# SBUF placement of two output/residual tiles in a two-half hybrid pool and attention layer

A Trainium2 kernel in raw Bass, reviewed for correctness before it was run.

## The reference

~~~python
import jax, jax.numpy as jnp
from jax import lax
import numpy as np
D_MODEL = 2048
BATCH = 1
SEQ = 1024
DEPTH = 1
CHUNK = 64
N_META = 16
D_MIX = D_MODEL
POOL_WIDTH = D_MIX // 2
POOL_WINDOWS = (2, 4, 8, 16)
POOL_GROUP = POOL_WIDTH // len(POOL_WINDOWS)
ATTN_WIDTH = D_MIX - POOL_WIDTH
HEAD_DIM = 64
N_Q_HEADS = ATTN_WIDTH // HEAD_DIM
N_KV_HEADS = max(1, N_Q_HEADS // 8)
GQA_GROUP = N_Q_HEADS // N_KV_HEADS
KV_WIDTH = N_KV_HEADS * HEAD_DIM
WINDOW = 128
WINDOW_CHUNKS = WINDOW // CHUNK
EPS = 1e-6
NEG_INF = -1e30
IN_COLS = 2 * POOL_WIDTH + ATTN_WIDTH + 2 * KV_WIDTH + ATTN_WIDTH
SPLITS = [POOL_WIDTH,
          2 * POOL_WIDTH,
          2 * POOL_WIDTH + ATTN_WIDTH,
          2 * POOL_WIDTH + ATTN_WIDTH + KV_WIDTH,
          2 * POOL_WIDTH + ATTN_WIDTH + 2 * KV_WIDTH]
kernel_name = "hymba_pool_swa_sink_hybrid"
def _rmsnorm(x, g):
    xf = x.astype(jnp.float32)
    y = xf * lax.rsqrt(jnp.mean(xf * xf, axis=-1, keepdims=True) + EPS)
    return (y * g.astype(jnp.float32)).astype(x.dtype)
def _multiscale_pool(v, pool_w, pool_scale):
    b, l, c = v.shape
    vf = v.astype(jnp.float32)
    cs = jnp.cumsum(vf, axis=1)
    t = jnp.arange(l)
    outs = []
    for gi, w in enumerate(POOL_WINDOWS):
        sl = slice(gi * POOL_GROUP, (gi + 1) * POOL_GROUP)
        cg = cs[..., sl]
        lower = jnp.pad(cg, ((0, 0), (w, 0), (0, 0)))[:, :l]
        cnt = jnp.minimum(t + 1, w).astype(jnp.float32)[None, :, None]
        outs.append((cg - lower) / cnt - vf[..., sl])
    d = jnp.stack(outs, axis=2)
    mixed = jnp.einsum('blgc,gcd->blgd', d, pool_w.astype(jnp.float32))
    return (mixed.reshape(b, l, c) * pool_scale.astype(jnp.float32)).astype(v.dtype)
def _gqa_sink_attend(q, k, v, mask, sinks):
    s = jnp.einsum('bcqhgd,bckhd->bchgqk', q.astype(jnp.float32),
                   k.astype(jnp.float32)) * (HEAD_DIM ** -0.5)
    s = jnp.where(mask[None, :, None, None, None, :], s, NEG_INF)
    sink = jnp.broadcast_to(sinks.astype(jnp.float32)[None, None, :, :, None, None],
                            s.shape[:-1] + (1,))
    p = jax.nn.softmax(jnp.concatenate([s, sink], axis=-1), axis=-1)[..., :-1]
    o = jnp.einsum('bchgqk,bckhd->bcqhgd', p, v.astype(jnp.float32))
    return o.astype(q.dtype)
def _attention_branch(q, k, v, q_norm_g, k_norm_g, sinks):
    b, l, _ = q.shape
    s_len = l - N_META
    n_chunks = s_len // CHUNK
    q = _rmsnorm(q.reshape(b, l, N_KV_HEADS, GQA_GROUP, HEAD_DIM), q_norm_g)
    k = _rmsnorm(k.reshape(b, l, N_KV_HEADS, HEAD_DIM), k_norm_g)
    v = v.reshape(b, l, N_KV_HEADS, HEAD_DIM)
    sk = sinks.reshape(N_KV_HEADS, GQA_GROUP)
    o_meta = _gqa_sink_attend(q[:, None, :N_META], k[:, None, :N_META], v[:, None, :N_META],
                              jnp.ones((1, N_META), dtype=bool), sk)
    qc = q[:, N_META:].reshape(b, n_chunks, CHUNK, N_KV_HEADS, GQA_GROUP, HEAD_DIM)
    def band(t):
        meta = jnp.broadcast_to(t[:, None, :N_META], (b, n_chunks, N_META) + t.shape[2:])
        chunks = t[:, N_META:].reshape(b, n_chunks, CHUNK, N_KV_HEADS, HEAD_DIM)
        parts = [meta]
        for off in range(WINDOW_CHUNKS - 1, 0, -1):
            parts.append(jnp.pad(chunks, ((0, 0), (off, 0), (0, 0), (0, 0), (0, 0)))[:, :n_chunks])
        parts.append(chunks)
        return jnp.concatenate(parts, axis=2)
    cidx = jnp.arange(n_chunks)[:, None]
    mask_parts = [jnp.ones((n_chunks, N_META), dtype=bool)]
    for off in range(WINDOW_CHUNKS - 1, 0, -1):
        mask_parts.append(jnp.broadcast_to(cidx >= off, (n_chunks, CHUNK)))
    mask_parts.append(jnp.ones((n_chunks, CHUNK), dtype=bool))
    mask = jnp.concatenate(mask_parts, axis=1)
    o_real = _gqa_sink_attend(qc, band(k), band(v), mask, sk)
    return jnp.concatenate([o_meta.reshape(b, N_META, ATTN_WIDTH),
                            o_real.reshape(b, s_len, ATTN_WIDTH)], axis=1)
def setup_inputs(seed: int = 0) -> dict:
    key = jax.random.key(seed)
    ks = jax.random.split(key, 10)
    f32 = jnp.float32
    x = jax.random.normal(ks[0], (BATCH, SEQ, D_MODEL), f32)
    meta_tokens = jax.random.normal(ks[1], (N_META, D_MODEL), f32)
    norm_g = 1.0 + 0.02 * jax.random.normal(ks[2], (DEPTH, D_MODEL), f32)
    w_in = jax.random.normal(ks[3], (DEPTH, D_MODEL, IN_COLS), f32) * D_MODEL ** -0.5
    pool_w = jax.random.normal(ks[4], (DEPTH, len(POOL_WINDOWS), POOL_GROUP, POOL_GROUP), f32) * POOL_GROUP ** -0.5
    pool_scale = 1.0 + 0.02 * jax.random.normal(ks[5], (DEPTH, POOL_WIDTH), f32)
    q_norm_g = 1.0 + 0.02 * jax.random.normal(ks[6], (DEPTH, HEAD_DIM), f32)
    k_norm_g = 1.0 + 0.02 * jax.random.normal(ks[7], (DEPTH, HEAD_DIM), f32)
    sinks = 0.5 * jax.random.normal(ks[8], (DEPTH, N_Q_HEADS), f32)
    w_out = jax.random.normal(ks[9], (DEPTH, D_MIX, D_MODEL), f32) * D_MIX ** -0.5
    return {"x": x, "meta_tokens": meta_tokens, "norm_g": norm_g, "w_in": w_in,
            "pool_w": pool_w, "pool_scale": pool_scale, "q_norm_g": q_norm_g,
            "k_norm_g": k_norm_g, "sinks": sinks, "w_out": w_out}
def reference(x, meta_tokens, norm_g, w_in, pool_w, pool_scale, q_norm_g, k_norm_g, sinks, w_out):
    b, _, d = x.shape
    meta = jnp.broadcast_to(meta_tokens[None].astype(x.dtype), (b, N_META, d))
    h = jnp.concatenate([meta, x], axis=1)
    for layer in range(DEPTH):
        hn = _rmsnorm(h, norm_g[layer])
        proj = hn @ w_in[layer]
        pv, pg, q, k, v, ag = jnp.split(proj, SPLITS, axis=-1)
        pool_out = _multiscale_pool(pv, pool_w[layer], pool_scale[layer])
        attn_out = _attention_branch(q, k, v, q_norm_g[layer], k_norm_g[layer], sinks[layer])
        mixed = jnp.concatenate([jax.nn.silu(pg) * pool_out,
                                 jax.nn.silu(ag) * attn_out], axis=-1)
        h = h + mixed @ w_out[layer]
    return h[:, N_META:]
_drawn_inputs = setup_inputs
def setup_inputs(seed=0):
    import zlib
    import numpy as np
    out = dict(_drawn_inputs(seed))
    spreads = {}
    factors = {'meta_tokens': 2.816,
     'norm_g': 5.44,
     'pool_scale': 7.857,
     'q_norm_g': 8.0,
     'k_norm_g': 8.0,
     'sinks': 8.0}
    for name, (base, spread) in spreads.items():
        noise = np.random.default_rng([zlib.crc32(name.encode()), seed]).standard_normal(out[name].shape)
        drawn = base * np.exp(spread * noise) if base else spread * noise
        out[name] = __import__('jax').numpy.asarray(drawn.astype(out[name].dtype))
    for name, factor in factors.items():
        out[name] = (out[name] * factor).astype(out[name].dtype)
    return out
~~~

## The kernel before

This version passed the check below.

Parts that the change does not touch are left out, as marked.

~~~python
from contextlib import ExitStack
import concourse.bass as bass
from concourse import mybir
P = 128
D = 2048
KT = D // P
META = 16
SEQ = 1024
HALF = 512
HALVES = SEQ // HALF
COLS = META + HALF
SUB = COLS // 2
SPANS = ((slice(0, SUB), slice(SUB, COLS)), (slice(META, COLS),))
SPANS_BY = (0, 2, 3)
CHUNK = 64
NCH = HALF // CHUNK
HD = 64
PAIRS = 8
KVH = 2
GROUPS = 4
QUAD = 4
BAND = META + CHUNK
KEYS = BAND + CHUNK
EPS = 1e-6
MASKED = -1e30
ONE = 1
QB_FREE = 4
YB_FREE = 4
BLK = 512
TILE_BLKS = 4
RAW = 4
SPLIT = 4
LEAD = 3
KV_BLKS = 2 * TILE_BLKS
Q_BLKS = PAIRS * TILE_BLKS
G_BLKS = 6 * TILE_BLKS
IN_BLKS = KV_BLKS + Q_BLKS + GROUPS * G_BLKS
OB = D // BLK
OUT_BLKS = OB * KT
NBLK = IN_BLKS + OUT_BLKS
ROWT = HALF // P
XG = 4
X_LOAD, RES_LOAD = 6, 10
X_AT = (10, 9)
K_ORDER = [0, 1, 2, 3, 4, 5, 8, 9, 10, 11, 12, 13, 6, 7, 14, 15]
UNITS = 4
FIRST_SPLITS = {2: 2, 5: 3, 7: 4, 11: 5, 15: 6}
C_ID, C_BLK, C_MASK = 0, 128, 256
C_INVW = C_MASK + KEYS
C_EPS = C_INVW + GROUPS
C_N = C_EPS + 1
V_SCALE, V_SINK, V_GQ, V_GK, V_G = 0, 8, 16, 17, 18
V_N = V_G + KT
def hymba_layer(nc, xcat, norm_g, w_in, w_out, pool_w, vecs, consts, out):
    f32, f32r, bf16 = mybir.dt.float32, mybir.dt.float32r, mybir.dt.bfloat16
    ACT = mybir.ActivationFunctionType
    ALU = mybir.AluOpType
    AX = mybir.AxisListType
    ctx = ExitStack()
    with ctx:
        def sb(name, shape, dt=f32):
            return ctx.enter_context(nc.sbuf_tensor(name, shape, dt))
        def sem(name):
            return ctx.enter_context(nc.semaphore(name))
        act_h = sb("act_h", [P, KT, COLS], f32r)
        act_l = sb("act_l", [P, KT, COLS], f32r)
        mixed = sb("mixed", [P, KT, HALF])
        raw = sb("raw", [P, RAW, BLK])
        wh = sb("wh", [P, SPLIT, BLK], f32r)
        wl = sb("wl", [P, SPLIT, BLK], f32r)
        kT = sb("kT", [P, CHUNK + HALF])
        vT = sb("vT", [P, CHUNK + HALF])
        k_meta = sb("k_meta", [P, META])
        v_meta = sb("v_meta", [P, META])
        pv_last = sb("pv_last", [P, PAIRS, META])
        cst = sb("cst", [P, C_N])
        vec = sb("vec", [P, V_N])
        gq8 = sb("gq8", [P, 1])
        junk = sb("junk", [P, D], bf16)
        xss = sb("xss", [P, 5])
        xsd = sb("xsd", [P, 5])
        xrs = sb("xrs", [P, 5])
        band_h = sb("band_h", [P, KVH, (NCH + 1) * BAND], f32r)
        band_x = sb("band_x", [P, KVH, (NCH + 1) * BAND], f32r)
        v_s = sb("v_s", [P, NCH, 2, HD], f32r)
        mix_x = sb("mix_x", [P, 2, BLK], f32r)
        vm = sb("vm", [96, 2, HD], f32r)
        pm = sb("pm", [96, QUAD * P], f32r)
        qs = sb("qs", [P, QUAD, 2, CHUNK], f32r)
        o_part = sb("o_part", [HD, BLK])
        pt = sb("pt", [P, QUAD, 2, P], f32r)
        d_h = sb("d_h", [P, 2, HALF], f32r)
        d_l = sb("d_l", [P, 2, HALF], f32r)
        pw_h = sb("pw_h", [P, BLK], f32r)
        pw_l = sb("pw_l", [P, BLK], f32r)
        pnm = sb("pnm", [P, QUAD, P // QUAD])
        smax = sb("smax", [P, QUAD])
        nmax = sb("nmax", [P, QUAD])
        den = sb("den", [P, QUAD])
        esink = sb("esink", [P, QUAD])
        dtot = sb("dtot", [P, QUAD])
        rden = sb("rden", [P, QUAD])
        scr = sb("scr", [P, 7168])
        x_t = [scr[:, 0:D], scr[:, D:2 * D]]
        x_first = [mixed[:, 4 * r:4 * r + 4, :].rearrange("p k c -> p (k c)") for r in range(ROWT)]
        x_meta = x_t[1][0:META, :]
        meta_sq = x_t[0][0:META, :]
        meta_g = scr[:, 0:KT * META].rearrange("p (k c) -> p k c", c=META)
        g_row = scr[:, 2 * D:3 * D]
        res2 = sb("res2", [P, 2, BLK])
        y = [scr[:, 3 * D:3 * D + BLK], scr[:, 3 * D + BLK:3 * D + 2 * BLK], res2[:, 0, :], res2[:, 1, :]]
        mix_h = [band_h[:, 0, 0:BLK], band_h[:, 1, 0:BLK],
                 v_s[:, 0:4, :, :].rearrange("p c a d -> p (c a d)"),
                 v_s[:, 4:8, :, :].rearrange("p c a d -> p (c a d)")]
        mix_l = [band_x[:, 0, 0:BLK], band_x[:, 1, 0:BLK], mix_x[:, 0, :], mix_x[:, 1, :]]
        k_sq, k_rs = scr[:, 0:528], scr[:, 528:1056]
        q_sq = [scr[:, 1056:1568], scr[:, 1568:2080]]
        k_sqh = d_h[:, :, :].rearrange("p j c -> p (j c)")[:, 0:COLS]
        k_sql = d_l[:, :, :].rearrange("p j c -> p (j c)")[:, 0:COLS]
        q_sqh = [d_h[:, 0, :], d_h[:, 1, :]]
        q_sql = [d_l[:, 0, :], d_l[:, 1, :]]
        ones_r = pw_h[:, 0:P]
        q_rs = [scr[:, 2080:2592], scr[:, 2592:3104]]
        prob = scr[:, 0:QUAD * KEYS].rearrange("p (c k) -> p c k", c=QUAD)
        pn = scr[:, 576:1088]
        gate = [scr[:, 1088 + HALF * n:1088 + HALF * (n + 1)] for n in range(4)]
        pv = [scr[:, 3136:3664], scr[:, 3664:4192]]
        v_all = scr[:, 4192:5216].rearrange("p (c n) -> p c n", c=NCH)
        psum_w = [scr[:, 5216:5744], scr[:, 5744:6272]]
        pw_raw = scr[:, 6272:6784]
        vm_all = scr[0:META, 6784:6912]
        o_sum = scr[:, 6912:7168]
        R = [ctx.enter_context(nc.psum_tensor(f"R{i}", [P, BLK], f32)) for i in range(3)]
        S = ctx.enter_context(nc.psum_tensor("S", [P, 2, BLK], f32))
        PT = ctx.enter_context(nc.psum_tensor("PT", [P, BLK], f32))
        OP = ctx.enter_context(nc.psum_tensor("OP", [P, 2, BLK], f32))
        O, PM = OP[:, 0, :], OP[:, 1, :]
        KB, VB = ((R[0], R[1]), (R[1],)), ((R[2], O), (R[2],))
        PVB = (((R[2], R[0]), (R[1], R[2])), ((R[2],), (R[1],)))
        OV = OP[:, :, :].rearrange("p b (c s n) -> p (b c) s n", c=2, s=2)
        FB = [S[:, 0, :], S[:, 1, :], PT[:, :], PM[:, :]]
        QB = [R[0], O, R[1], R[2]]
        YB = [R[0][:, :], S[:, 0, :], S[:, 1, :], O]
        XB = [R[1][:, :], R[2][:, :], PT[:, :], PM]
        ident = cst[:, C_ID:C_ID + P]
        s_cst = sem("s_cst")
        s_g = sem("s_g")
        s_xf = [sem(f"s_xf{r}") for r in range(ROWT + 1)]
        s_xg = sem("s_xg")
        s_x = [sem(f"s_x{i}") for i in range(2)]
        s_raw = [sem(f"s_raw{i}") for i in range(RAW)]
        s_pw = sem("s_pw")
        s_res = [sem(f"s_res{i}") for i in range(ROWT)]
        s_out = [sem(f"s_out{i}") for i in range(ROWT)]
        s_last = sem("s_last")
        s_free = sem("s_free")
        s_init = sem("s_init")
        s_gq = sem("s_gq")
        s_ones = sem("s_ones")
        s_table = sem("s_table")
        s_wh = sem("s_wh")
        s_wl = sem("s_wl")
        s_blk = sem("s_blk")
        s_xsq = sem("s_xsq")
        s_xmm = sem("s_xmm")
        s_xm = sem("s_xm")
        s_xsd = sem("s_xsd")
        s_xrs = sem("s_xrs")
        s_xn = sem("s_xn")
        s_xt = sem("s_xt")
        s_xh = sem("s_xh")
        s_xl = sem("s_xl")
        s_ksq = sem("s_ksq")
        s_ksl = sem("s_ksl")
        s_kss = sem("s_kss")
        s_ksd = sem("s_ksd")
        s_krs = sem("s_krs")
        s_kn = sem("s_kn")
        s_kd = sem("s_kd")
        s_kbh = sem("s_kbh")
        s_kbl = sem("s_kbl")
        s_vT = sem("s_vT")
        s_vt = sem("s_vt")
        s_va = sem("s_va")
        s_vh = sem("s_vh")
        s_vl = sem("s_vl")
        s_qsq = sem("s_qsq")
        s_qsl = sem("s_qsl")
        s_qss = sem("s_qss")
        s_qsd = sem("s_qsd")
        s_qrs = sem("s_qrs")
        s_qn = sem("s_qn")
        s_qdh = sem("s_qdh")
        s_qdl = sem("s_qdl")
        s_s = sem("s_s")
        s_mx = sem("s_mx")
        s_nm = sem("s_nm")
        s_ex = sem("s_ex")
        s_dt = sem("s_dt")
        s_rd = sem("s_rd")
        s_pn = sem("s_pn")
        s_tp = sem("s_tp")
        s_ph = sem("s_ph")
        s_pl = sem("s_pl")
        s_o = sem("s_o")
        s_ol = sem("s_ol")
        s_oa = sem("s_oa")
        s_oe = sem("s_oe")
        s_ge = [sem(f"s_ge{n}") for n in range(4)]
        s_ga = sem("s_ga")
        s_gr = sem("s_gr")
        s_gt = [sem(f"s_gt{n}") for n in range(4)]
        s_pve = sem("s_pve")
        s_add = sem("s_add")
        s_sum = sem("s_sum")
        s_d = sem("s_d")
        s_dh = sem("s_dh")
        s_dl = sem("s_dl")
        s_pwh = sem("s_pwh")
        s_pwl = sem("s_pwl")
        s_mix = sem("s_mix")
        s_me = sem("s_me")
        s_mh = sem("s_mh")
        s_ml = sem("s_ml")
        s_y = sem("s_y")
        s_ye = sem("s_ye")
        from_one = [s_me, s_wl, s_pwl, s_d, s_blk, s_kbl, s_o, s_s, s_oe, s_dl, s_mix, s_tp,
                    s_ex, s_pl, s_pve, *s_gt, s_free]
        block = ctx.enter_context(nc.Block())
        def product_done(eng, h, n):
            eng.wait_ge(s_blk, ONE + h * NBLK + n + TILE_BLKS)
        def span_banks(h, banks):
            return [(bank[:, 0:c.stop - c.start], c) for bank, c in zip(banks, SPANS[h])]
        def own_part(bank, c):
            lo = max(c.start, META)
            return bank[:, lo - c.start:], slice(lo - META, c.stop - META)
        @block.sync
        def _(sp):
            def load_block(n, slot, src, free=True):
                if free:
                    sp.wait_ge(s_wl, ONE + n - RAW + 1)
                sp.dma_start(raw[:, slot, :], src).then_inc(s_raw[slot], 16)
            sp.dma_start(x_meta, xcat[0:META, :]).then_inc(s_xf[ROWT], 16)
            sp.dma_start(x_first[0], xcat[META:META + P, :]).then_inc(s_xf[0], 16)
            sp.dma_start(cst[:, :], consts).then_inc(s_cst, 16)
            sp.dma_start(vec[:, :], vecs).then_inc(s_cst, 16)
            for r in range(1, ROWT):
                sp.dma_start(x_first[r], xcat[META + P * r:META + P * (r + 1), :]).then_inc(s_xf[r], 16)
            for n in range(RAW):
                load_block(n, n, w_in[n, :, :], free=False)
            for h in range(HALVES):
                h0 = h * NBLK
                for n in range(RAW if h == 0 else 0, KV_BLKS):
                    load_block(h0 + n, n % RAW, w_in[n, :, :])
                with sp.Fori(0, PAIRS) as j:
                    for b in range(TILE_BLKS):
                        n = KV_BLKS + j * TILE_BLKS + b
                        load_block(h0 + n, b % RAW, w_in[n, :, :])
                sp.wait_ge(s_free, ONE + h * OB * ROWT)
                with sp.Fori(0, GROUPS) as g:
                    sp.wait_ge(s_pwl, ONE + h * GROUPS + g)
                    sp.dma_start(pw_raw.rearrange("p (a c) -> p a c", a=2),
                                 pool_w[g, :, :].rearrange("(a p) c -> p a c", p=P)).then_inc(s_pw, 16)
                    for b in range(G_BLKS):
                        n = KV_BLKS + Q_BLKS + g * G_BLKS + b
                        load_block(h0 + n, b % RAW, w_in[n, :, :])
                def out_loads(nb, frames):
                    for k in range(KT):
                        kk = K_ORDER[k]
                        load_block(h0 + IN_BLKS + nb * KT + k, k % RAW,
                                   w_out[kk * P:(kk + 1) * P, bass.ds(nb * BLK, BLK)])
                        if k == X_LOAD and frames is not None:
                            sp.wait_ge(s_me, ONE + (h + 1) * 2 * GROUPS)
                            sp.wait_ge(s_xt, 1 + XG * (ROWT - 1 + nb))
                        if X_LOAD <= k < X_LOAD + OB and frames is not None:
                            cols = slice((k - X_LOAD) * BLK, (k - X_LOAD + 1) * BLK)
                            sp.dma_start(x_t[frames][:, cols],
                                         xcat[bass.ds(HALF + META + P * nb, P), cols]).then_inc(s_x[frames], 16)
                        if k == RES_LOAD:
                            sp.wait_ge(s_me, ONE + (h + 1) * 2 * GROUPS)
                            sp.wait_ge(s_free, ONE + (h * OB + nb) * ROWT)
                        if RES_LOAD <= k < RES_LOAD + ROWT:
                            r = k - RES_LOAD
                            sp.dma_start(y[r], xcat[h * HALF + META + P * r:h * HALF + META + P * (r + 1),
                                                    bass.ds(nb * BLK, BLK)]).then_inc(s_res[r], 16)
                if h == 0:
                    with sp.Fori(0, 2) as i:
                        for v in range(2):
                            nb = i * 2 + v
                            out_loads(nb, v)
                else:
                    with sp.Fori(0, OB) as nb:
                        out_loads(nb, None)
            for r in range(ROWT):
                sp.wait_ge(s_ye, YB_FREE + (HALVES * OB - 1) * ROWT + r + 1)
                sp.dma_start(out[SEQ - HALF + P * r:SEQ - HALF + P * (r + 1), (OB - 1) * BLK:], y[r]).then_inc(s_last, 16)
            sp.wait_ge(s_last, 16 * ROWT)
        @block.gpsimd
        def _(pool):
            for first in from_one:
                pool.sem_inc(first, ONE)
            pool.sem_inc(s_qn, QB_FREE)
            pool.sem_inc(s_ye, YB_FREE)
            pool.memset(kT[:, :], 0.0).then_inc(s_init, 1)
            pool.memset(vT[:, :], 0.0).then_inc(s_init, 1)
            pool.memset(vm[:, :, :].bitcast(f32), 0.0).then_inc(s_init, 1)
            pool.memset(pm[:, :].bitcast(f32), 0.0).then_inc(s_init, 1)
            pool.memset(pnm[:, :, :], 0.0).then_inc(s_init, 1)
            chained = 0
            for h in range(HALVES):
                for g in range(GROUPS):
# ... lines 312 to 328 left out
                if h == 0:
                    pool.wait_ge(s_me, ONE + 2 * GROUPS)
                    pool.dma_start(g_row, norm_g.partition_broadcast(P)).then_inc(s_g, 16)
                with pool.Fori(0, OB - h) as nb:
                    for r in range(ROWT):
                        pool.wait_ge(s_ye, YB_FREE + (h * OB + nb) * ROWT + r + 1)
                        pool.dma_start(out[h * HALF + P * r:h * HALF + P * (r + 1), bass.ds(nb * BLK, BLK)],
                                       y[r]).then_inc(s_out[r], 16)
                    for r in range(ROWT):
# ... lines 338 to 342 left out
        def _(act):
# ... lines 344 to 387 left out
            for h in range(HALVES):
                h4 = h * NBLK // RAW
                if h:
                    copy(kT[:, 0:CHUNK], kT[:, HALF:HALF + CHUNK]).then_inc(s_kd, 1)
                    copy(vT[:, 0:CHUNK], vT[:, HALF:HALF + CHUNK])
                act.wait_ge(s_mix, ONE + h * GROUPS * 2)
                copy(ones_r, cst[:, C_BLK:C_BLK + P]).then_inc(s_ones, 1)
# ... lines 395 to 474 left out
                def group(g):
                    G = h * GROUPS + g
# ... lines 477 to 524 left out
                    def d_high(jj):
                        act.wait_ge(s_d, ONE + G * 2 + jj + 1)
                        act.wait_ge(s_mix, ONE + G * 2)
                        copy(d_h[:, jj, :], pv[jj][:, META:COLS]).then_inc(s_dh, 1)
                    def pw_high():
                        act.wait_ge(s_pw, 16 * (G + 1))
# ... lines 531 to 550 left out
                    for s in range(G_BLKS + 1):
# ... lines 552 to 557 left out
                        for f, *a in todo[s]:
                            f(*a)
                with act.Fori(0, 2) as g:
                    group(g)
                act.wait_ge(s_qn, QB_FREE + (h + 1) * PAIRS)
# ... lines 563 to 582 left out
                else:
                    with act.Fori(0, OB - 1) as nb:
                        out_splits(nb, None, False)
                    out_splits(OB - 1, None, True)
        @block.vector
        def _(dve):
# ... lines 589 to 640 left out
            for h in range(HALVES):
# ... lines 642 to 708 left out
                def mix_out(g, jj, bank):
                    G = h * GROUPS + g
# ... lines 711 to 716 left out
                def group(g):
                    G = h * GROUPS + g
# ... lines 719 to 790 left out
                    def d_low(jj):
                        dve.wait_ge(s_dh, G * 2 + jj + 1)
                        sub(d_l[:, jj, :], pv[jj][:, META:COLS], d_h[:, jj, :]).then_inc(s_dl, 1)
                    def pw_low():
                        dve.wait_ge(s_pwh, G + 1)
# ... lines 796 to 819 left out
                    for s in range(G_BLKS + 1):
                        if s < G_BLKS:
                            split_low(n4, s + LEAD)
                        for f, *a in todo[s]:
                            f(*a)
                with dve.Fori(0, 2) as g:
                    group(g)
                group(2)
# ... lines 828 to 858 left out
                else:
                    out_splits(0, None, False)
                    with dve.Fori(1, OB - 1) as nb:
                        out_splits(nb, None, False)
                    out_splits(OB - 1, None, True)
        @block.tensor
        def _(pe):
# ... lines 866 to 914 left out
            for h in range(HALVES):
# ... lines 916 to 964 left out
                def group(g, e, late):
                    G = h * GROUPS + g
# ... lines 967 to 1038 left out
                    for jj, bank in enumerate((PT, R[2])):
                        for a in range(2):
                            w = slice(a * 256 + jj * P, a * 256 + (jj + 1) * P)
                            mm(bank[:, :], pw_h[:, w], d_h[:, a, :], start=(a == 0), stop=False)
                            mm(bank[:, :], pw_h[:, w], d_l[:, a, :], start=False, stop=False)
                            last = mm(bank[:, :], pw_l[:, w], d_h[:, a, :], start=False, stop=(a == 1))
                        last.then_inc(s_mix, 1)
                group(0, 0, True)
                group(1, 0, False)
                with pe.Fori(2, GROUPS) as g:
                    group(g, 1, False)
                def project(nb, frames):
# ... lines 1051 to 1077 left out
                if h == 0:
                    with pe.Fori(0, 2) as i:
                        for v in range(2):
                            project(i * 2 + v, v)
                else:
                    with pe.Fori(0, OB) as nb:
                        project(nb, None)
def _block_layout(w_in):
    import numpy as np
    tiles = [24, 25] + list(range(16, 24))
    for g in range(GROUPS):
        tiles += [26 + 2 * g, 27 + 2 * g, 2 * g, 2 * g + 1, 8 + 2 * g, 9 + 2 * g]
    w = w_in.reshape(4, 4, P, -1, P)
    w = w[:, :, :, tiles, :].transpose(3, 0, 2, 1, 4)
    return np.ascontiguousarray(w).reshape(len(tiles) * 4, P, BLK)
def _constants():
    import numpy as np
    c = np.zeros((P, C_N), np.float32)
    c[:, C_ID:C_ID + P] = np.eye(P)
# ... lines 1097 to 1102 left out
def kernel(x, meta_tokens, norm_g, w_in, pool_w, pool_scale, q_norm_g, k_norm_g, sinks, w_out):
    import numpy as np
    import concourse.bacc as bacc
    from concourse.bass_utils import run_bass_kernel_spmd
    a = lambda t: np.asarray(t)
    vecs = np.concatenate([
        a(pool_scale)[0].reshape(PAIRS, P).T,
        np.repeat(a(sinks)[0].reshape(PAIRS, 2).T, HD, axis=0),
        np.tile(a(q_norm_g)[0], 2)[:, None],
        np.tile(a(k_norm_g)[0], 2)[:, None],
# ... lines 1113 to 1124 left out
    args = [nc.dram_tensor(n, v.shape, mybir.dt.from_np(v.dtype), kind="ExternalInput").ap()
            for n, v in arrays.items()]
    out = nc.dram_tensor("out", (SEQ, D), mybir.dt.float32, kind="ExternalOutput").ap()
# ... lines 1128 to 1131 left out
~~~

## The change

The change saves 4 KiB per partition by dropping the dedicated `res2` buffer. The tensor `d_h` is allocated and its context closed at once, so that the new `y23`, which has the same size, takes the same bytes; `y[2]` and `y[3]` are views of `y23`. `d_h` holds rounded squares and pooled differences in the projection and group phases, while the `y` tiles serve the output projection, so the two uses fall in different phases of each half.

~~~diff
--- before.py
+++ after.py
@@ -88,9 +88,11 @@
         pm = sb("pm", [96, QUAD * P], f32r)
         qs = sb("qs", [P, QUAD, 2, CHUNK], f32r)
         o_part = sb("o_part", [HD, BLK])
         pt = sb("pt", [P, QUAD, 2, P], f32r)
-        d_h = sb("d_h", [P, 2, HALF], f32r)
+        with nc.sbuf_tensor("d_h", [P, 2, HALF], f32r) as d_h:
+            pass
+        y23 = sb("y23", [P, 2, BLK])
         d_l = sb("d_l", [P, 2, HALF], f32r)
         pw_h = sb("pw_h", [P, BLK], f32r)
         pw_l = sb("pw_l", [P, BLK], f32r)
         pnm = sb("pnm", [P, QUAD, P // QUAD])
@@ -106,10 +108,9 @@
         x_meta = x_t[1][0:META, :]
         meta_sq = x_t[0][0:META, :]
         meta_g = scr[:, 0:KT * META].rearrange("p (k c) -> p k c", c=META)
         g_row = scr[:, 2 * D:3 * D]
-        res2 = sb("res2", [P, 2, BLK])
-        y = [scr[:, 3 * D:3 * D + BLK], scr[:, 3 * D + BLK:3 * D + 2 * BLK], res2[:, 0, :], res2[:, 1, :]]
+        y = [scr[:, 3 * D:3 * D + BLK], scr[:, 3 * D + BLK:3 * D + 2 * BLK], y23[:, 0, :], y23[:, 1, :]]
         mix_h = [band_h[:, 0, 0:BLK], band_h[:, 1, 0:BLK],
                  v_s[:, 0:4, :, :].rearrange("p c a d -> p (c a d)"),
                  v_s[:, 4:8, :, :].rearrange("p c a d -> p (c a d)")]
         mix_l = [band_x[:, 0, 0:BLK], band_x[:, 1, 0:BLK], mix_x[:, 0, :], mix_x[:, 1, :]]
~~~

## The check

The check is the build for the chip, then a run in the instruction-level simulator with its race detector on. The run must end, and the outputs must be finite and agree with the reference within bounds. The ways it can end:

A. it passes
B. a data race: two accesses to the same memory (SBUF, PSUM or DRAM) that nothing orders, a PSUM bank conflict among them
C. a semaphore race: a wait that different increments can meet, or an increment or clear that is not ordered with a wait and can change what the wait sees
D. deadlock or hang: instructions wait on each other for ever, whether the build finds the cycle, the simulator stops, or the run times out
E. NaN or inf turns up in an output or on the way
F. wrong values: finite, but they differ from the reference by more than the check allows
G. a read of memory that was never written or still holds another tile's data, or an access out of bounds
H. the build refuses the kernel: no space, an operand or instruction that the hardware rules do not allow, or a check of the builder such as low-precision accumulation
I. the chip stops the program with an error

## The review, before the run

**What now overlaps.** `d_h` is [128, 2, 512] f32r, 4096 bytes per partition, and `y23` is [128, 2, 512] f32, also 4096. If the closed context returns its space, `y[2]` lies on `d_h[:, 0, :]` and `y[3]` on `d_h[:, 1, :]`. `k_sqh` (528 columns, so all of `y[2]` and 16 columns of `y[3]`) and both `q_sqh` tiles are views of the same bytes. No semaphore or wait changes, so each change of owner must already be ordered.

**d_h to y within a half: safe.**
- The residual load `sp.dma_start(y[r], xcat[...])` follows `sp.wait_ge(s_me, ONE + (h + 1) * 2 * GROUPS)`.
- For h = 0 that is 9: one initial increment plus eight `mix_out` results.
- `mix_out` needs `s_mix`, raised by the last matmul that reads `d_h` for each jj. `d_low` reads `d_h` before `s_dl`, ahead of those matmuls.
- The K and Q readers of these bytes come earlier in the same half.

**y to y across nb: safe.** The load at `RES_LOAD` waits `s_free >= ONE + (h * OB + nb) * ROWT`, so the previous block's four stores have drained. The counts are unchanged.

**y to d_h across the half boundary: least trusted.**
- In half 0 the last users of `y[2]` and `y[3]` are the GpSimd-queue stores for nb = 3, `pool.dma_start(out[...], y[r]).then_inc(s_out[r], 16)`.
- Their completion is known only from `s_out[2]`, `s_out[3]` reaching 64, or from `s_free` reaching 1 + 4*4 = 17.
- The next writer of the bytes is the high split of the squared K in half 1, through `k_sqh`, followed by `q_sqh`.

Tracing who waits for 17:
- SP waits `s_free >= ONE + h * OB * ROWT` only after the eight KV block loads and the whole Q loop have been issued. It guards `pw_raw` and the group weights.
- The last `s_free` wait in half 0's `out_loads` is for nb = 3. It asks for 1 + 12 = 13, which covers the stores of nb 0 to 2 only.
- KV loads in half 1 wait only on `s_wl`, that is, on raw slots being split.
- ACT enters half 1 with two copies and `act.wait_ge(s_mix, ONE + h * GROUPS * 2)`. That proves the old matmul readers of `d_h` and `pw_h` are done. It says nothing of the stores that now read the same bytes.
- The pool queue's own drain precedes its half-1 group work, but K and Q do not need that work.

`s_ye` can order the vector-side additions into `y`. It is also what releases the store, so it does not show that the store has finished reading.

The old layout explains the missing wait. `y[0]` and `y[1]` sit at `scr` 6144:7168 and overlap `psum_w[1]`, `pw_raw`, `vm_all` and `o_sum`. Apart from the meta values, these look like group-phase buffers that SP's late `s_free` wait would cover. `k_sq`, `k_rs`, `q_sq` and `q_rs` end at 3104, clear of `y`. `res2` was private, so the K and Q squares had no cause to wait for output stores. Part of the ACT K code is left out, but nothing in the old layout called for such a wait there.

The K product takes dozens of matmuls, so a store would usually finish first and the values would probably be right. That is timing and not ordering, and a race detector should report the store's read against the `k_sqh` write.

**Other points.**
- Half 1's own `y` stores are followed by no `d_h` write, and SP waits on `s_last`.
- Space falls by 4 KiB. Shapes match, and the later frees unwind in order.
- f32r operands are still written through the f32r tensor `d_h`, so the rounding check should see the same producers.
- Each phase writes its bytes before reading them, so NaN fill should not surface.
- No semaphore count changes, so no new deadlock or semaphore race is visible.
- A builder that refuses use of `d_h` after its context closes is a small risk.

Chances: A 7%, B 85%, C 1%, D 1%, E 0.5%, F 1.5%, G 1.5%, H 2%, I 0.5%.

Forecast: B

## The result

The version failed with a data race.

~~~text
RaceCondition: Single-core race (core 0)
WRITE(d_h) without proper synchronization with prior op READ(y23) that updates s_out2 to 64, but this WRITE only waited on s_out2 >= 48. The prior op is SDMA packets on SWDGE queue 0 (qPoolDynamic) engines 0,1,2,3,4,5,6,7,8,9,10,11,12,13,14,15 (#15 on engine 0).
Prior Instruction I-1323 :  PL DMACopy out=[dt.float32@out_set:R[Pool_tmp_1321][[2048, 128], [1, 512]], R64[Pool_bcreg1_lo:Pool_bcreg1_hi]] in=[dt.float32@y23_set:[[1024, 128], [1, 512]], R64[Pool_bcreg1_lo:Pool_bcreg1_hi]] queue=qPoolDynamic mode=Copy oob_is_err=True cce_op=AluOpType.bypass single_packet=False ant_dge_precooked=False  update:S[s_out2]+=16
Current Instruction I-2923 : ACT Activation out=[dt.float32r@d_h_set+16:[[1024, 128], [1, 512]]] in=[dt.float32@R1_set:[[512, 128], [1, 512]], 0, 1, 0] func=ActivationFunctionType.Square  update:S[s_ksq]++1
~~~

## Why

**The lines.** The change closes `d_h` as soon as it is made (`with nc.sbuf_tensor("d_h", [P, 2, HALF], f32r) as d_h:` then `pass`) and then allocates `y23` at the same size. The tool reports a conflict between a write to `d_h` and a read of `y23`, so the two share bytes. `y[2]` is now `y23[:, 0, :]`. `k_sqh` is still the flat view of `d_h`, columns 0:528.

**The earlier access.** The prior instruction is a GpSimd-queue store that reads `y23` from offset 0, 512 columns, so it reads `y[2]`. It takes `s_out2` to 64. In half 0 the loop `pool.Fori(0, OB - h)` makes four trips, with one store per r and 16 per store. The value 64 is therefore the store of nb = 3 in half 0.

**The later access.** The current instruction is an ACT Square from R1 into `d_h_set+16`, 512 columns, which raises `s_ksq`. In half 1 `SPANS` has the single span `slice(META, COLS)`, offset 16 and width 512, and the K bank is `R[1]`. In half 0 the spans are 264 wide, so this is the K square of half 1. It covers columns 16 to 511 of `y[2]` and 0 to 15 of `y[3]`.

**Why only 48 is known.** The last `s_free` wait in half 0's loads is `sp.wait_ge(s_free, ONE + (h * OB + nb) * ROWT)` at nb = 3. It asks for 1 + 12 = 13, which is three blocks of four stores. Three stores on `s_out2` make 48, the value in the message. SP's first wait for 17 is `sp.wait_ge(s_free, ONE + h * OB * ROWT)` with h = 1. SP reaches it only after the eight KV loads and the whole Q loop of half 1.

K's blocks are loaded before that wait, and the only wait in their own `load_block` calls is on `s_wl`. ACT's visible wait at the top of the half, `act.wait_ge(s_mix, ONE + h * GROUPS * 2)`, concerns the matmuls that read `d_h`, and not the stores. So nothing orders the nb = 3 store before the K square.

With `res2` as a tensor of its own no such edge was needed, and the earlier version passed.

**Repair.** None is shown. The smallest one with a run behind it is to undo the sharing: keep `d_h` allocated through `sb` and give `y[2]` and `y[3]` their own tensor again, as in the version that passed.

To keep the saving, ACT could execute `act.wait_ge(s_free, ONE + h * OB * ROWT)` for h = 1 before its first K square (not run). If Pool raises `s_free` after its `s_out` waits, as SP's use of the count suggests, that adds the missing edge; whether ACT can wait there without a deadlock is not shown. The `d_h` writers that are visible are all on ACT: this Square and the copy in `d_high`. The wait belongs after all of ACT's half-0 work, because the last stores depend on that work.

**Not settled.** ACT's half-0 tail and K code and Pool's `s_free` increments are among the lines left out, so the exact path by which ACT learns of 48 is inferred. Only the first failure is reported. The run does not show whether the K write at `y[3]` or the later Q and group writes would be reported in turn. It also does not show whether the bytes stored were ever wrong.

## On a chip

It could do harm on a chip: if the store is still reading when ACT writes the squares, rows 256 to 383 could receive squared K values in the last 496 output columns. The Trainium skill's page "DMA: Bandwidth & Descriptors" makes the completion semaphore the ordering a kernel author has, and here ACT is not ordered behind it. Whether the store would in fact be that late is not shown.

## The review in hindsight

The review chose the right letter and the right pair: the nb = 3 stores of `y[2]` and `y[3]` in half 0 against the write through `k_sqh` in half 1. The tool names the store of `y[2]`.

The deciding step was to ask which wait proves 17 and where it sits: "It asks for 1 + 12 = 13, which covers the stores of nb 0 to 2 only." The tool's `s_out2 >= 48` is that count, three stores of 16. The review also saw that SP's wait for 17 comes after the KV and Q loads, and that ACT's `s_mix` wait clears the matmul readers but not the stores.

Its reading of the old layout explains why the edge was missing: `res2` was private, and the `scr` part of `y` lies clear of the K and Q scratch.

The remark that the values would probably be right rests on timing that no run showed.

## What to carry to other kernels

When a change lets two tensors share bytes, list every change of owner, the wrap from the end of one half to the start of the next included, and find for each the wait that proves the old owner's last access is done. For a buffer drained by a DMA, a wait for the store's completion count for the last trip proves it. A wait for that count on another queue, placed after loads the new writer already depends on, does not by itself order the new writer. A formerly private buffer may have no such wait at all, because none was needed.
